# A change to a kernel

A Trainium2 kernel in raw Bass. Each change is traced through the code before it is run; then its result is given, and at the end why.

## The inputs

From the reference program:

~~~python
D_MODEL = 1024
BATCH = 1
SEQ = 512
DEPTH = 2
DEC_BATCH = 1
DEC_SEQ = 32
PAST_LEN = 512
CHUNK = 64
BAND_CHUNKS = 8
WINDOW_A = BAND_CHUNKS * CHUNK
HA = 8
DHA = 64
HB = 4
DHB = 64
HC = 4
DHC = 128
N_MEM = 256
REL_CLIP = 128
D_FF = 2816
QBLOCK = 128
D_MIX = HA * DHA + HB * 2 * DHB
D_IN = 3 * HA * DHA + 3 * HB * 2 * DHB
EPS = 1e-6
NEG_INF = -1e30
kernel_name = 'streaming_hybrid_band_diff_encoder'
_drawn_inputs = setup_inputs
def setup_inputs(seed: int = 0) -> dict:
    key = jax.random.key(seed)
    ks = jax.random.split(key, 21)
    def nrm(k, shape, scale):
        return jax.random.normal(k, shape, jnp.float32) * scale
    wa = min(WINDOW_A, PAST_LEN)
    return {
        'x_prompt': nrm(ks[0], (BATCH, SEQ, D_MODEL), 1.0),
        'x_sample': nrm(ks[1], (DEC_BATCH, DEC_SEQ, D_MODEL), 1.0),
        'mem_prompt': nrm(ks[2], (BATCH, N_MEM, D_MODEL), 1.0),
        'cache_a_k': nrm(ks[3], (DEPTH, DEC_BATCH, wa, HA, DHA), 1.0),
        'cache_a_v': nrm(ks[4], (DEPTH, DEC_BATCH, wa, HA, DHA), 1.0),
        'cache_b_k': nrm(ks[5], (DEPTH, DEC_BATCH, PAST_LEN, HB, 2, DHB), 1.0),
        'cache_b_v': nrm(ks[6], (DEPTH, DEC_BATCH, PAST_LEN, HB, 2 * DHB), 1.0),
        'cache_mem_k': nrm(ks[7], (DEPTH, DEC_BATCH, N_MEM, HC, DHC), 1.0),
        'cache_mem_v': nrm(ks[8], (DEPTH, DEC_BATCH, N_MEM, HC, DHC), 1.0),
        'norm_g': 1.0 + nrm(ks[9], (DEPTH, 8, D_MODEL), 0.05),
        'w_ffn_gu': nrm(ks[10], (DEPTH, 2, D_MODEL, 2 * D_FF), D_MODEL ** -0.5),
        'w_ffn_dn': nrm(ks[11], (DEPTH, 2, D_FF, D_MODEL), D_FF ** -0.5),
        'w_in': nrm(ks[12], (DEPTH, D_MODEL, D_IN), D_MODEL ** -0.5),
        'rel_bias': nrm(ks[13], (DEPTH, HA, 2 * REL_CLIP + 1), 0.1),
        'diff_lambda': nrm(ks[14], (DEPTH, 4, DHB), 0.1),
        'subln_g': 1.0 + nrm(ks[15], (DEPTH, 2 * DHB), 0.05),
        'w_out': nrm(ks[16], (DEPTH, D_MIX, D_MODEL), D_MIX ** -0.5),
        'mem_norm_g': 1.0 + nrm(ks[17], (DEPTH, D_MODEL), 0.05),
        'w_cq': nrm(ks[18], (DEPTH, D_MODEL, HC * DHC), D_MODEL ** -0.5),
        'w_ckv': nrm(ks[19], (DEPTH, D_MODEL, 2 * HC * DHC), D_MODEL ** -0.5),
        'w_co': nrm(ks[20], (DEPTH, HC * DHC, D_MODEL), (HC * DHC) ** -0.5),
    }
def setup_inputs(seed=0):
    import zlib
    import numpy as np
    out = dict(_drawn_inputs(seed))
    spreads = {}
    factors = {'rel_bias': 5.054}
    for name, (base, spread) in spreads.items():
        noise = np.random.default_rng([zlib.crc32(name.encode()), seed]).standard_normal(out[name].shape)
        drawn = base * np.exp(spread * noise) if base else spread * noise
        out[name] = __import__('jax').numpy.asarray(drawn.astype(out[name].dtype))
    for name, factor in factors.items():
        out[name] = (out[name] * factor).astype(out[name].dtype)
    return out
~~~

## The kernel

This version passes the check below. Parts that the changes do not touch are left out, as marked.

~~~python
import math
import numpy as np
import concourse.bass as bass
import concourse.mybir as mybir
F32 = mybir.dt.float32
F32R = mybir.dt.float32r
ACT = mybir.ActivationFunctionType
ALU = mybir.AluOpType
AX = mybir.AxisListType
DEPTH, D, DFF = 2, 1024, 2816
SEQ, SAMPLE, NMEM, PAST = 512, 32, 256, 512
T = SEQ + SAMPLE
H = T // 2
KD = D // 128
# ... lines 15 to 21 left out
GU, DN, IN, OUT, CKV, CQ, CO = 22, 8, 12, 4, 4, 2, 2
AT_IN = GU + DN
# ... lines 24 to 26 left out
AT_CO = AT_CQ + CQ
AT_FFN = [0, AT_CO + CO]
PAIRS = AT_FFN[1] + GU + DN
DNB = KF // 2
# ... lines 31 to 156 left out
def build(nc, x_prompt, x_sample, mem_prompt, cache_a_k, cache_a_v, cache_b_k, cache_b_v,
# ... lines 158 to 161 left out
    at = [(16512 + 31) // 32 * 32]
    def place(name, shape, dtype=F32, offset=None):
        size = int(np.prod(shape[1:])) * 4
        if offset is None:
            offset = at[0]
            at[0] += (size + 31) // 32 * 32
        return nc.alloc_sbuf_tensor_at(name, shape, dtype, offset=offset)
# ... lines 169 to 175 left out
    y_ffn = place("y_ffn", [128, KD, T], offset=u_lo_at)
    w_raw = place("w_raw", [128, 2, DNB * 128])
    w_hi = place("w_hi", [128, 2, DNB * 128], F32R)
    w_lo = place("w_lo", [128, 2, DNB * 128], F32R)
    square = place("square", [128, 2, T])
    sumsq = place("sumsq", [128, T])
    r_pre_at = at[0]
# ... lines 183 to 199 left out
    masktile_at = at[0]
# ... lines 201 to 208 left out
    headinv = place("headinv", [128, 4 * (NT + 1)])
    q_stack = place("q_stack", [128, 4, 2 * SAMPLE])
    dist = place("dist", [128, TABW])
    arena = at[0]
# ... lines 213 to 218 stand in the diff
    qk = place("qk", [128, 16, T])
    v_nat_at = at[0]
    v_nat = place("v_nat", [128, NT + 1, 1024])
    fresh_at = at[0]
    fresh = place("fresh", [128, 2, T])
    kc_t_at = at[0]
    kc_t = place("kc_t", [128, 4, PAST])
    kc_nat_at = at[0]
    kc_nat = place("kc_nat", [128, 2, 512])
    vc_at = at[0]
    vc = place("vc", [128, 4, 512])
    table = place("table", [128, 2, TABW])
    k_nat_at = at[0]
# ... lines 232 to 236 left out
    y_mix = place("y_mix", [128, KD, T], offset=arena)
    qc = place("qc", [128, 4, T], offset=arena + KD * T * 4)
    mem = place("mem", [128, 2, D], offset=arena + (KD + 4) * T * 4)
    m_hi = place("m_hi", [128, KD, NMEM], F32R, offset=v_nat_at)
    m_lo = place("m_lo", [128, KD, NMEM], F32R, offset=v_nat_at + KD * NMEM * 4)
    mk_t = place("mk_t", [128, 4, NMEM], offset=v_nat_at + 2 * KD * NMEM * 4)
    mv_t = place("mv_t", [128, 2, NMEM], offset=fresh_at)
    cmk_t = place("cmk_t", [128, 4, NMEM], offset=kc_t_at)
    mk_nat = place("mk_nat", [128, 2, 512], offset=kc_t_at + 4 * NMEM * 4)
    cmk_nat = place("cmk_nat", [128, 2, 512], offset=kc_nat_at)
    mv_nat = place("mv_nat", [128, 2, 512], offset=vc_at)
    cmv = place("cmv", [128, 2, 512], offset=vc_at + 4096)
    memsquare = place("memsquare", [128, D], offset=k_nat_at)
# ... lines 250 to 255 stand in the diff
    SQ = (sq_gu, sq_in, sq_cq, sq_gu)
    x_nat = place("x_nat", [128, NT + 1, D], offset=arena)
    gains_nat = place("gains_nat", [18, D], offset=arena + 24576)
    sub_nat = place("sub_nat", [DEPTH, 128], offset=arena + 28672)
    lam_in = place("lam_in", [128, DEPTH, 4, 64], offset=arena + 29696)
    lam_prod = place("lam_prod", [128, 64], offset=arena + 32768)
    lam_dot = place("lam_dot", [128, 2 * DEPTH], offset=arena + 33280)
    lam_exp = place("lam_exp", [128, 2 * DEPTH], offset=arena + 33536)
    bias_in = place("bias_in", [16, 257], offset=arena + 34816)
    bias_rev = place("bias_rev", [16, 767], offset=arena + 104448)
    masktile = place("masktile", [64, 64], offset=masktile_at)
    y_nat = place("y_nat", [128, 2, D], offset=arena)
    psum = nc.alloc_psum_tensor("psum", [128, 8, 512], F32)
# ... lines 269 to 273 left out
    w_loaded = [sem(f"w_loaded{s}") for s in range(2)]
    w_hi_ready, w_lo_ready, chunk_done = sem("w_hi_ready"), sem("w_lo_ready"), sem("chunk_done")
# ... lines 276 to 278 left out
    rev_ready, rev_stored, tab_made, tab_masked = sem("rev_ready"), sem("rev_stored"), sem("tab_made"), sem("tab_masked")
# ... lines 280 to 323 left out
    def slot_ap(slot, rows, n, start=0):
# ... lines 325 to 332 left out
    def w_blocks(ring, slot, n=8):
        return ring[:, slot, 0:n * 128]
# ... lines 335 to 353 left out
        slot = h % 4
# ... lines 355 to 367 left out
    def _(sp):
        def load(pair, slot, src, first=False, n=8):
            if not first:
                sp.wait_ge(w_hi_ready, 2 * pair + slot - 1)
                sp.wait_ge(w_lo_ready, 2 * pair + slot - 1)
                settled(sp)
            blocks = w_blocks(w_raw, slot, n).rearrange("p (k n) -> p k n", k=src.shape[1])
            sp.dma_start(blocks, src).then_inc(w_loaded[slot], 16)
# ... lines 376 to 390 left out
        def tiles(base, w, pairs, start=0):
# ... lines 392 to 395 left out
        def load_cache_keys(l, g, k):
            slot = k if g == 0 else k % 2
            if g:
                sp.wait_ge(slot_ready, l * TOTAL["use"] + CACHE_USES[k if k < 2 else 4 + k - 2] + 1)
            sp.dma_start(key_tile(slot), k_cache[g][l][bass.ds(k * 128, 128), :]).then_inc(kc_loaded[slot], 16)
        def load_table(l, h):
            if h >= 4:
                sp.wait_ge(biased, l * TOTAL["biased"] + LAST_BIASED["A", h - 4])
            sp.dma_start(prompt_table(h), tab_dram[l * 8 + h, :, 128:TABW]).then_inc(tab_loaded[h % 4], 16)
        def load_stack_table(l, g):
            if g:
                sp.wait_ge(biased, l * TOTAL["biased"] + STACKS[0]["scores"][0]["biased"] + 1)
            for j in range(STACK):
                sp.dma_start(stack_table[SAMPLE * j:SAMPLE * j + SAMPLE, :], tab_dram[l * 8 + STACK * g + j, 0:SAMPLE, 0:T]
                             ).then_inc(stack_loaded, 16)
        for s in range(2):
            load(0, s, w_gu_v[0][:, :, s * DFF:s * DFF + 128], first=True)
        for l in range(DEPTH):
            base = l * PAIRS
# ... lines 415 to 421 stand in the diff
            sp.dma_start(vc[:, :, :], v_cache[0][l].rearrange("(k p) n -> p k n", p=128)).then_inc(vc_loaded, 16)
            load_table(l, 0)
            load_table(l, 1)
            tiles(base + AT_IN, w_in_v[l], IN, 2)
            pair(base + AT_OUT, w_out_v[l], 0)
            sp.wait_ge(fresh_ready, l * 24 + 24)
            sp.wait_ge(fresh_turned, l * 16 + 16)
            sp.wait_ge(qk_kept, l * 16 + 16)
# ... lines 430 to 442 left out
            sp.wait_ge(values_done, l * TOTAL["unit"] + STACKS[1]["unit"] + 1)
            sp.dma_start(vc[:, :, :], v_cache[1][l].rearrange("(k p) n -> p k n", p=128)).then_inc(vc_loaded, 16)
            sp.wait_ge(values_done, l * TOTAL["unit"] + OWN_COUNT["unit"])
            sp.wait_ge(v_stored, l * 64 + 64)
            sp.dma_start(mem[:, :, :], mem_prompt.rearrange("b (k p) d -> p (b k) d", p=128)).then_inc(mem_loaded, 16)
            sp.dma_start(cmk_nat[:, :, :], fl(cache_mem_k)[l].rearrange("(k p) n -> p k n", p=128)).then_inc(cmk_loaded, 16)
            sp.dma_start(cmv[:, :, :], fl(cache_mem_v)[l].rearrange("(k p) n -> p k n", p=128)).then_inc(cmv_loaded, 16)
# ... lines 450 to 461 left out
    def _(pool):
# ... lines 463 to 480 left out
        pool.dma_start(rev_dram[:, 0:767], bias_rev[:, :]).then_inc(rev_stored, 16)
        pool.wait_ge(rev_stored, 16)
# ... lines 483 to 524 left out
        pool.wait_ge(k_stored, 64 * DEPTH)
        pool.wait_ge(v_stored, 64 * DEPTH)
        pool.wait_ge(mem_stored, 32 * DEPTH)
    @block.tensor
    def _(pe):
# ... lines 530 to 532 left out
        def sweeps(pair, slot, bank, inputs, blocks, first, last, half=None, hook=None):
            n = len(blocks)
            pe.wait_ge(w_hi_ready, 2 * pair + slot + 1)
            for i in range(2 * n):
                if hook and i % 3 == 0:
                    hook(i // 3)
                b, low = divmod(i, 2)
                term(w_hi, slot, b, bank, inputs(blocks[b])[low], first and i == 0, False, half)
            pe.wait_ge(w_lo_ready, 2 * pair + slot + 1)
# ... lines 542 to 547 left out
        def term(weight, slot, b, bank, xs, start, stop, half=None):
# ... lines 549 to 554 left out
        def product(slot, b, bank, xs, start, stop, half=None):
# ... lines 556 to 559 left out
        def token_sums(sums, half, bank, col):
            for i, start in enumerate(GROUPS):
                t = half * H + start
                mm = pe.matmul(psum[:, bank, col + i:col + i + 1], sums[:, t:t + 128], ones[:, 0:1], start=True, stop=True)
# ... lines 564 to 579 left out
            token_sums(sumx, 0, bank, 0)
            token_sums(sumx, 1, bank, 3).then_inc(x_norm, 1)
        def spread_x(q, half, bank):
            pe.wait_ge(x_inverse, q + 1)
# ... lines 584 to 593 stand in the diff
            def sweep(slot, half, weight, part, ks=range(KD), last=False):
                for k in ks:
                    mm = one(slot, half, weight, part, k, last)
# ... lines 597 to 638 stand in the diff
        def h_in(k):
            return h_hi[:, k, :], h_lo[:, k, :]
        def ffn(l, f):
            q = 4 * l + 3 * f
            n = 2 * l + f
            st = 3 * f
            base = l * PAIRS + AT_FFN[f]
            def tile(pair, bank, local):
                for s in range(2):
                    pe.wait_ge((gate_scaled, up_scaled)[s], n * KF + local - 1)
                    sweeps(pair, s, bank + 2 * s, u_in, range(KD), True, True).then_inc(chunk_done, 1)
            late_norms(base, q)
            sweeps(base + 1, 0, 4, u_in, range(KD), True, True).then_inc(chunk_done, 1)
# ... lines 652 to 659 left out
            sweeps(base + 1, 1, 6, u_in, range(KD), True, True, 1).then_inc(chunk_done, 1)
# ... lines 661 to 679 left out
            sweeps(pair, 0, 2, h_in, range(DNB), True, False, 1, early).then_inc(chunk_done, 1)
            sweeps(pair, 1, 2, h_in, range(DNB, KF), False, True, 1).then_inc(chunk_done, 1)
# ... lines 682 to 687 left out
        def down(l, st, n, pair, parity, m):
            if not (isinstance(m, int) and m < 2):
                pe.wait_ge(y_ready, l * Y_AT[4] + Y_AT[st] + m - 1)
            sweeps(pair, 0, 2 * parity, h_in, range(DNB), True, False).then_inc(chunk_done, 1)
            pe.wait_ge(h_lo_ready, (n + 1) * KF)
            sweeps(pair, 1, 2 * parity, h_in, range(DNB, KF), False, True).then_inc(chunk_done, 1)
        def early_out(l):
            pair = l * PAIRS + AT_OUT
            pe.wait_ge(split_lo, l * TOTAL["split"] + 4)
            for m in range(2):
# ... lines 698 to 701 left out
                pe.wait_ge(w_lo_ready, 2 * pair + m + 1)
# ... lines 703 to 708 left out
        def early_cross(l):
            pe.wait_ge(w_lo_ready, 2 * (l * PAIRS + AT_CO) + 1)
# ... lines 711 to 713 left out
        def attention(l, steps):
            for step in steps:
                for it in step["uses"]:
# ... lines 717 to 719 left out
                    if it["use"] == "cache":
# ... lines 721 to 731 left out
                        for m in range(4):
                            mm = turn(bank_ap(bank, 128, 128, m * 128), src[:, m * 128:(m + 1) * 128])
                    elif it["use"] == "out":
# ... lines 735 to 747 left out
                        for i in range(NT if stacked else NT + 1):
                            mm = turn(bank_ap(bank, 128, rows_of(i), i * 128),
                                      o_nat[0:rows_of(i), it["tile"] % 4, i, :])
                        for half in range(2 if stacked else 0):
                            j = 2 * (it["tile"] % 2) + half
                            frames = slice(SAMPLE * j, SAMPLE * j + SAMPLE)
                            mm = pe.matmul(flat[64 * half:64 * half + 64, bank * 512 + SEQ:bank * 512 + T],
                                           o_nat[frames, it["tile"], NT, 64 * half:64 * half + 64], ident[frames, frames],
                                           start=True, stop=True)
                    else:
                        mm = score(l, it, bank)
                    mm.then_inc(slot_ready, 1)
                    if it["use"] == "out" and it["tile"] >= 5:
                        late_out(l, it["tile"] - 1)
                for u in step["turn"]:
# ... lines 763 to 774 left out
                    if u["stacked"] == "new":
                        mm = turn(psum[0:SAMPLE, 4 + ub, 0:rows], p[0:rows, PAST:PAST + SAMPLE])
                    else:
                        if u["stacked"]:
                            n = PAST
                        for k in range((n + 127) // 128):
                            keys = min(128, n - k * 128)
                            mm = turn(psum[0:keys, 4 + ub, k * rows:(k + 1) * rows], p[0:rows, k * 128:k * 128 + keys])
                    mm.then_inc(turned, 1)
                for u in step["value"]:
                    ub, rows, h = u["unit"] % 2, rows_in(u), u["h"]
                    pe.wait_ge(turned_kept, l * TOTAL["turned"] + u["turned"])
                    if u["stacked"] == "new":
                        g = h // STACK
                        mm = pe.matmul(psum[:, 7 - ub, 0:256], turned_home(u)[0:SAMPLE, 0:128],
# ... lines 790 to 795 left out
                    if u["stacked"]:
                        g = h // STACK
                        pe.wait_ge(vc_loaded, l * 32 + 16)
                        for k in range(4):
                            mm = pe.matmul(psum[:, 6 + ub, 0:256], turned_home(u)[:, k * 128:(k + 1) * 128],
# ... lines 801 to 813 left out
                    for k in range(tiles):
# ... lines 815 to 822 left out
                        mm = pe.matmul(psum[0:rows, 6 + ub, 0:128],
# ... lines 824 to 826 left out
        def score(l, it, bank):
# ... lines 828 to 836 left out
            if u["stacked"]:
# ... lines 838 to 843 left out
                for half in range(2):
                    tile = h // 2 + half
                    out = flat[64 * half:64 * half + 64, bank * 512:bank * 512 + T]
                    mm = pe.matmul(out[:, PAST:T], q_stack[:, tile, :], qk[:, 4 + tile, SEQ:T], start=True, stop=True)
# ... lines 848 to 864 left out
        for k in range(KD):
            if k >= 2:
                pe.wait_ge(x_ready, k - 1)
            for i in range(NT + 1):
                mm = turn(slot_ap(k % 2, 128, rows_of(i), i * 128),
                          x_nat[0:rows_of(i), i, k * 128:(k + 1) * 128])
            mm.then_inc(x_turned, 1)
        pe.wait_ge(x_ready, KD)
        pe.wait_ge(setup_vals, 5)
        for l in range(DEPTH):
            base = l * PAIRS
            ffn(l, 0)
            def turn_fresh(g, m):
# ... lines 878 to 882 left out
                for i in range(NT + 1):
                    mm = turn(flat[0:rows_of(i), 2048 + par * 1024 + i * 128:2048 + par * 1024 + i * 128 + 128],
                              fresh[:, par, i * 128:i * 128 + rows_of(i)])
                mm.then_inc(fresh_turned, 1)
# ... lines 887 to 893 left out
            for g in range(2):
                for m in range(12):
# ... lines 896 to 899 left out
                    elif g or m >= 2:
                        sweeps(base + AT_IN + g * 6 + m // 2, m % 2, in_bank(g, m), u_in, range(KD), True, True,
                               hook=norms if (g, m) == (0, 2) else None).then_inc(chunk_done, 1)
# ... lines 903 to 911 left out
            for m in range(KD):
                if m >= 4:
                    pe.wait_ge(y_ready, y_count(l, 1, m - 2))
                if m in (5, 6):
                    pe.wait_ge(mem_normed, l * 2 + 2)
                    for k in range(4 * (m - 5), 4 * (m - 4)):
                        if k >= 4:
                            pe.wait_ge(m_lo_ready, l * 8 + k - 3)
                        for i in range(2):
                            mm = turn(psum[:, 4 + k % 4, i * 128:(i + 1) * 128], mem[:, i, k * 128:(k + 1) * 128])
                        mm.then_inc(mem_turned, 1)
                if m >= 2:
                    pe.wait_ge(w_lo_ready, 2 * (base + AT_OUT) + m + 1)
                for k in range(0 if m >= 2 else KD - 1, KD):
                    product(m % 2, k, OUT_BANK[m], u_in(k), k == 0, k == KD - 1)
                pe_last[0].then_inc(chunk_done, 1)
# ... lines 928 to 933 left out
            for m in range(KD + 1):
                if m < KD:
                    if m >= 2:
                        pe.wait_ge(kv_kept, l * 8 + m - 1)
                    sweeps(base + AT_CKV + m // 2, m % 2, m % 2, lambda k: (m_hi[:, k, :], m_lo[:, k, :]), range(KD),
                           True, True, hook=memory_norms if m == 0 else None).then_inc(chunk_done, 1)
# ... lines 940 to 942 left out
                if m >= 1:
# ... lines 944 to 948 left out
                    for i in range(2):
                        mm = turn(psum[:, 2 + t % 2, i * 128:(i + 1) * 128], src[:, i * 128:(i + 1) * 128])
                    mm.then_inc(kv_turned, 1)
# ... lines 952 to 958 left out
            for m in range(2, 4):
# ... lines 960 to 963 left out
                sweeps(base + AT_CQ + 1, m % 2, CQ_BANK[m], u_in, range(KD), True, True,
                       hook=spreads if m == 2 else None).then_inc(chunk_done, 1)
# ... lines 966 to 968 left out
            def cross_out(m, half=None):
                j, t = divmod(m, 2)
                pe.wait_ge(w_lo_ready, 2 * (base + AT_CO) + j + 1)
                for k in range(0 if m else 3, 4):
                    product(j % 2, 2 * k + t, CO_BANK[m], u_in(k), k == 0, k == 3, half)
                if t and half != 0:
                    pe_last[0].then_inc(chunk_done, 1)
# ... lines 976 to 994 left out
        for i in range(NT + 1):
            pe.wait_ge(x_ready, 32 * DEPTH + (4 if i < 2 else 8))
            if i >= 2:
                pe.wait_ge(y_kept, i - 1)
            for k in range(KD):
                mm = turn(slot_ap(i % 2, rows_of(i), 128, k * 128), x[:, k, i * 128:i * 128 + rows_of(i)])
            mm.then_inc(y_turned, 1)
    @block.scalar
    def _(act):
        def copy(out, src, scale=1.0):
            return act.activation(out, src, ACT.Copy, scale=scale)
        def cut_hi(pair, slot, first=False, n=8):
            act.wait_ge(w_loaded[slot], 16 * (pair + 1))
# ... lines 1008 to 1013 stand in the diff
            if m >= 2:
                before = (m - 2, half) if (m - 2, half) in PIECES[st] else (m - 2, None)
                act.wait_ge(y_summed, s_count(l, st, piece_of(st, *before)))
            if half is None:
                src, sq, dst = banks(bank), two(square[:, m % 2, :]), two(y[:, m, :])
            else:
                src, sq, dst = psum[:, bank + half, 0:H], square[:, m % 2, cols], y[:, m, cols]
            act.activation(sq, src, ACT.Square).then_inc(y_squared, 1)
            act.activation(dst, src, ACT.Copy, scale=gains[:, m, post:post + 1]).then_inc(y_ready, 1)
        def root_of_y(l, st, half):
            act.wait_ge(y_norm, 8 * l + 2 * st + half + 1)
            act.activation(root_y[:, 3 * half:3 * half + 3], psum[:, 4 + half, 0:3], ACT.Sqrt, bias=eps[:, :], scale=1.0 / D
                           ).then_inc(y_root, 1)
        def root_of_x(q, bank):
            act.wait_ge(x_norm, q + 1)
            act.activation(root_x[:, :], psum[:, bank, 0:6], ACT.Sqrt, bias=eps[:, :], scale=1.0 / D).then_inc(x_root, 1)
        def keep_r(q, half, bank):
            act.wait_ge(x_spread, 2 * q + half + 1)
            copy(r_pre[:, half_of(half)], psum[:, bank, 0:H]).then_inc(r_pre_kept, 1)
        def high(q, half, k, gain):
            act.wait_ge(x_ready, 8 * q + (4 * half + k // 2 + 1 if q else k + 1))
            cols = half_of(half)
            act.activation(u_hi[:, k, cols], x[:, k, cols], ACT.Copy, scale=gains[:, k, gain:gain + 1]).then_inc(u_hi_ready, 1)
        def square_x(q, half, p):
            act.wait_ge(x_ready, 8 * q + (4 * half + p + 1 if q else 2 * p + 2))
            cols = half_of(half)
# ... lines 1040 to 1052 stand in the diff
            for p in range(4):
                square_x(q, 0, p)
# ... lines 1055 to 1064 stand in the diff
            base = l * PAIRS + AT_FFN[f]
            def tile(pair, parity, local, n_next=8, first=False):
                if not first:
                    cut_hi(pair + 1, 0, n=n_next)
                act.wait_ge(gate_scaled, n * KF + local + 1)
                act.activation(gate[:, parity, :], gate[:, parity, :], ACT.Silu).then_inc(gate_silu, 1)
                if not first:
                    cut_hi(pair + 1, 1, n=n_next)
                act.wait_ge(hidden, n * KF + local + 1)
                copy(tile_of(h_hi, local), up[:, parity, :]).then_inc(h_hi_ready, 1)
# ... lines 1075 to 1079 left out
            with act.Fori(1, GU // 2 - 1) as j:
                for s in range(2):
                    tile(base + 2 * j + s, s, 2 * j + s)
            tile(base + GU - 2, 0, GU - 2)
            tile(base + GU - 1, 1, GU - 1, n_next=DNB)
            warm(ACT.Sqrt)
            for m in range(DN - 1):
                cut_hi(base + GU + m + 1, 0, n=DNB)
# ... lines 1088 to 1104 stand in the diff
                root_of_y(l, st, 1)
        def attention(l, steps, between=()):
            for t, step in enumerate(steps):
                if t in between:
                    between[t]()
                for u in step["turn"]:
# ... lines 1111 to 1115 left out
                    if u["stacked"] == "new":
                        copy(home[0:SAMPLE, 0:rows], psum[0:SAMPLE, 4 + ub, 0:rows]).then_inc(turned_kept, 1)
# ... lines 1118 to 1121 left out
                    copy(home[:, 0:full], psum[:, 4 + ub, 0:full]).then_inc(turned_kept, 1)
# ... lines 1123 to 1158 left out
        def out_high(l, it):
            tile = it["tile"]
            act.wait_ge(slot_ready, l * TOTAL["use"] + it["use_no"] + 1)
            copy(u_hi[:, tile, :], bank_ap(it["bank"], 128, T), scale=sub_gain[:, :] if tile >= 4 else 1.0).then_inc(split_hi, 1)
        def scale_table(l, h):
            act.wait_ge(biased, l * TOTAL["biased"] + (LAST_BIASED["A", 4 + h] if h < 2 else LAST_BIASED["B", h - 2]))
            copy(table[:, h % 2, :], dist[:, :], scale=-SLOPES[h]).then_inc(tab_scaled, 1)
# ... lines 1166 to 1171 left out
        act.wait_ge(lam_dots, 2 * DEPTH)
# ... lines 1173 to 1175 left out
        for half in range(2):
# ... lines 1177 to 1182 left out
        for l in range(DEPTH):
# ... lines 1184 to 1186 left out
            for g in range(2):
                for m in range(12):
# ... lines 1189 to 1194 left out
                    if m < 8:
                        act.wait_ge(fresh_ready, l * 24 + g * 12 + m + 1)
                        copy(qk[:, g * 8 + m, :], fresh[:, m % 2, :], scale=0.125 if m < 4 else 1.0).then_inc(qk_kept, 1)
# ... lines 1198 to 1203 left out
            for m in range(KD):
# ... lines 1205 to 1212 left out
                if m in (5, 6):
                    for k in range(4 * (m - 5), 4 * (m - 4)):
                        act.wait_ge(mem_turned, l * 8 + k + 1)
                        act.activation(m_hi[:, k, :], psum[:, 4 + k % 4, 0:NMEM], ACT.Copy, scale=gains[:, k, 9:10]).then_inc(m_hi_ready, 1)
                act.wait_ge(chunk_done, 2 * (base + AT_OUT) + m + 1)
# ... lines 1218 to 1221 left out
            def keep_memory(t):
                act.wait_ge(kv_turned, l * 8 + t + 1)
                dst = (mk_nat if t < 4 else mv_nat)[:, :, (t % 4) * 128:(t % 4 + 1) * 128]
                copy(dst, psum[:, 2 + t % 2, 0:NMEM].rearrange("p (i n) -> p i n", i=2)).then_inc(kv_nat, 1)
# ... lines 1226 to 1244 left out
            crossed = base + AT_CO
            def keep_cross(p):
                m, half = CO_PIECES[p]
                if half is None or half == 1:
                    if m % 2:
                        act.wait_ge(chunk_done, 2 * crossed + m // 2 + 1)
                    else:
                        act.wait_ge(cross_tile, l * 8 + (m // 2 + 1 if half is None else 6 + (m - 4) // 2 + 1))
# ... lines 1253 to 1255 left out
            for j in range(2):
                keep_cross(2 * j)
                keep_cross(2 * j + 1)
# ... lines 1259 to 1272 stand in the diff
            act.wait_ge(y_kept, i + 1)
            dst = y_prompt[0, i * 128:(i + 1) * 128, :] if i < NT else y_sample[0]
            act.dma_start(dst, y_nat[0:rows_of(i), i % 2, :]).then_inc(y_stored[i % 2], 16)
# ... lines 1276 to 1278 left out
    def _(dve):
        def stt(out, a, scalar, b, op0, op1):
            return dve.scalar_tensor_tensor(out=out, in0=a, scalar=scalar, in1=b, op0=op0, op1=op1)
        def cut_lo(pair, slot, n=8):
# ... lines 1283 to 1288 stand in the diff
                return
            cols = half_of(half)
            dve.wait_ge(y_squared, y_count(l, st, p))
# ... lines 1292 to 1295 left out
        def recip_y(l, st, half):
            dve.wait_ge(y_root, 8 * l + 2 * st + half + 1)
            dve.reciprocal(inv_y[:, 3 * half:3 * half + 3], root_y[:, 3 * half:3 * half + 3]).then_inc(y_inverse, 1)
        def low(q, half, k, gain):
            cols = half_of(half)
            dve.wait_ge(u_hi_ready, 16 * q + 8 * half + k + 1)
            stt(u_lo[:, k, cols], x[:, k, cols], gains[:, k, gain:gain + 1], u_hi[:, k, cols].bitcast(F32),
                ALU.mult, ALU.subtract).then_inc(u_lo_ready, 1)
        def update_half(l, st, y, half, gain, between=None, later=None):
            q = 4 * l + st + 1
            cols = half_of(half)
            r = psum[:, R_BANK + half, 0:H].rearrange("p (o n) -> p o n", o=1).broadcast_to([128, 2, H])
            dve.wait_ge(y_spread, 8 * l + 2 * st + half + 1)
            for p in range(4):
                part = y[:, 2 * p:2 * p + 2, cols]
                dve.tensor_tensor(part, part, r, ALU.mult).then_inc(y_normed, 1)
                dve.wait_ge(y_normed, 8 * (q - 1) + 4 * half + p + 1)
                into = x[:, 2 * p:2 * p + 2, cols]
# ... lines 1314 to 1325 stand in the diff
            dve.wait_ge(x_squared, 8 * q + 4 * half + 4)
            dve.tensor_tensor(s[:, 0:4, cols], s[:, 0:4, cols], s[:, 4:8, cols], ALU.add).then_inc(x_summed, 1)
        def sum_x(q, half):
# ... lines 1329 to 1333 left out
            dve.wait_ge(x_summed, n + 2)
            dve.tensor_tensor(sumx[:, cols], s[:, 0, cols], s[:, 1, cols], ALU.add).then_inc(x_summed, 1)
        def inverse_x(q):
# ... lines 1337 to 1344 stand in the diff
            cut_lo(pair + 1, 1)
        def ffn(l, f, gain):
            q, n = 4 * l + 3 * f, 2 * l + f
            st = 3 * f
            base = l * PAIRS + AT_FFN[f]
            def tile(pair, parity, local, n_next=8, first=False):
                dve.wait_ge(chunk_done, 2 * pair + 1)
# ... lines 1352 to 1355 left out
                if not first:
                    cut_lo(pair + 1, 0, n_next)
                dve.wait_ge(chunk_done, 2 * pair + 2)
# ... lines 1359 to 1365 left out
                dve.tensor_tensor(tile_of(h_lo, local), up[:, parity, :], tile_of(h_hi, local).bitcast(F32),
                                  ALU.subtract).then_inc(h_lo_ready, 1)
# ... lines 1368 to 1371 left out
            with dve.Fori(1, GU // 2 - 1) as j:
                for s in range(2):
                    tile(base + 2 * j + s, s, 2 * j + s)
            tile(base + GU - 2, 0, GU - 2)
            tile(base + GU - 1, 1, GU - 1, n_next=DNB)
            for m in range(DN - 1):
                cut_lo(base + GU + m + 1, 0, DNB)
                add_y(l, st, m)
# ... lines 1380 to 1397 stand in the diff
        def attention(l, steps, between=()):
            for t, step in enumerate(steps):
                if t in between:
                    between[t]()
# ... lines 1402 to 1417 left out
        def out_low(l, it):
# ... lines 1419 to 1422 left out
            if tile >= 4:
                stt(u_lo[:, tile, :], src, sub_gain[:, :], high, ALU.mult, ALU.subtract).then_inc(split_lo, 1)
            else:
                dve.tensor_tensor(u_lo[:, tile, :], src, high, ALU.subtract).then_inc(split_lo, 1)
# ... lines 1427 to 1450 left out
        def combine(l, u):
            s0, s1 = (it["score"] for it in u["scores"])
            first, second = (probs_at(it) for it in u["scores"])
# ... lines 1454 to 1516 left out
        for n in range(DEPTH):
            stt(neglam_all[:, n:n + 1], lam_exp[:, 2 * n + 1:2 * n + 2], LAM_INIT[n],
                lam_exp[:, 2 * n:2 * n + 1], ALU.subtract, ALU.subtract).then_inc(setup_vals, 1)
        dve.wait_ge(setup_t, 1)
        dve.tensor_copy(gains_all[:, :, :], psum[:, 4, 0:KD * 18].rearrange("p (k n) -> p k n", k=KD)).then_inc(setup_vals, 1)
# ... lines 1522 to 1531 left out
        for half in range(2):
# ... lines 1533 to 1535 left out
        for l in range(DEPTH):
# ... lines 1537 to 1548 left out
            for g in range(2):
                for m in range(12):
# ... lines 1551 to 1554 left out
                    dve.wait_ge(chunk_done, 2 * (base + AT_IN) + w + 1)
# ... lines 1556 to 1581 left out
            for m in range(KD):
                if m in (5, 6):
                    for k in range(4 * (m - 5), 4 * (m - 4)):
                        dve.wait_ge(m_hi_ready, l * 8 + k + 1)
                        stt(m_lo[:, k, :], psum[:, 4 + k % 4, 0:NMEM], gains[:, k, 9:10], m_hi[:, k, :].bitcast(F32),
                            ALU.mult, ALU.subtract).then_inc(m_lo_ready, 1)
# ... lines 1588 to 1595 left out
            def memory_copy(m):
                if m < KD:
                    dve.wait_ge(chunk_done, 2 * (base + AT_CKV) + m + 1)
# ... lines 1599 to 1601 left out
                    dve.tensor_copy(dst, psum[:, m % 2, 0:NMEM]).then_inc(kv_kept, 1)
# ... lines 1603 to 1625 left out
            cut_lo(base + AT_CQ + 1, 1)
            inverse_x(q)
            dve.wait_ge(r_pre_kept, 2 * q + 2)
            for m in range(4):
                dve.wait_ge(chunk_done, 2 * (base + AT_CQ) + m + 1)
                stt(two(qc[:, m, :]), banks(CQ_BANK[m]), 128 ** -0.5, two(r_pre[:, :]), ALU.mult, ALU.mult).then_inc(qc_ready, 1)
            attention(l, CROSS, {7: lambda: cut_lo(base + AT_CQ + 2, 0), 10: lambda: cut_lo(base + AT_CQ + 2, 1)})
            crossed = base + AT_CO
            add_y(l, 2, 1)
            cut_lo(crossed + 1, 0)
            add_y(l, 2, 2)
            add_y(l, 2, 3)
# ... lines 1638 to 1656 stand in the diff
            late_sums(q + 1, crossed + 2)
            ffn(l, 1, 8)
        for i in range(NT + 1):
            dve.wait_ge(y_turned, i + 1)
# ... lines 1661 to 1667 left out
_OUTS = [(1, SEQ, D), (1, SAMPLE, D), (DEPTH, 1, SEQ, 8, 64), (DEPTH, 1, SEQ, 8, 64),
# ... lines 1669 to 1686 left out
~~~

## The check

Each version is built for the chip and then run in the instruction-level simulator with its race detector on. The run must end, and the outputs must be finite and agree with the reference within bounds. A version can fail by a data race, a semaphore race, a deadlock, NaN or inf, wrong values, a read of memory that it has not written, or a refusal by the build. The simulator fills memory that was never written with NaN and refuses most reads of bytes that still belong to an earlier tile.

## Change 1, to the kernel above

~~~diff
--- before.py
+++ after.py
@@ -213,6 +213,7 @@
     h_hi = place("h_hi", [128, KF, T], F32R)
     h_lo_at = at[0]
     h_lo = place("h_lo", [128, KF, T], F32R)
+    gate_at = at[0]
     gate = place("gate", [128, 2, T])
     up = place("up", [128, 2, T])
     at[0] = arena
@@ -250,6 +251,9 @@
     headsquare = place("headsquare", [128, 128], offset=fresh_at)
     kc_more = place("kc_more", [128, 2, 512], offset=o_nat_at + 2 * (NT + 1) * 128 * 4)
     stack_table = place("stack_table", [128, T], offset=r_pre_at)
+    first_hi = [place(f"first_hi{i}", [128, 1024], F32R, offset=gate_at + 8192 * i) for i in range(2)]
+    first_lo = [place("first_lo0", [128, 1024], F32R, offset=gate_at + 4096),
+                place("first_lo1", [128, 1024], F32R, offset=r_pre_at)]
     sq_gu = place("sq_gu", [128, KD, T], offset=h_lo_at + 14 * T * 4)
     sq_in = place("sq_in", [128, KD, T], offset=arena + 8 * T * 4)
     sq_cq = place("sq_cq", [128, KD, T], offset=k_nat_at)
@@ -415,7 +419,7 @@
             ffn(l, 0)
             pair(base + AT_IN, w_in_v[l], 0)
             pair(base + AT_IN, w_in_v[l], 1)
-            sp.wait_ge(chunk_done, (l * PAIRS + AT_IN) * 2)
+            sp.wait_ge(chunk_done, (l * PAIRS + AT_IN) * 2 + 2)
             sp.wait_ge(tab_masked, 16)
             for k in range(4):
                 load_cache_keys(l, 0, k)
@@ -584,10 +588,14 @@
             spread(inv_x, 3 * half, bank).then_inc(x_spread, 1)
         def first_chunks(pair, q, norm_late=None, spread_late=None, second=2):
             fresh = {(slot, half) for slot in range(2) for half in range(2)}
+            def weights(slot, low, k):
+                if norm_late:
+                    return (first_hi, first_lo)[low][slot][:, k * 128:(k + 1) * 128]
+                return (w_hi, w_lo)[low][:, slot, k * 128:(k + 1) * 128]
             def one(slot, half, weight, part, k, last=False):
                 u = (u_hi, u_lo)[part]
                 pe.wait_ge((u_hi_ready, u_lo_ready)[part], 16 * q + 8 * half + k + 1)
-                mm = pe.matmul(psum[:, (0, second)[slot] + half, 0:H], weight[:, slot, k * 128:(k + 1) * 128],
+                mm = pe.matmul(psum[:, (0, second)[slot] + half, 0:H], weights(slot, weight, k),
                                u[:, k, half * H:half * H + H], start=(slot, half) in fresh, stop=last and k == KD - 1)
                 fresh.discard((slot, half))
                 return mm
@@ -597,42 +605,39 @@
                 return mm
             pe.wait_ge(w_hi_ready, 2 * pair + 1)
             if norm_late:
-                sweep(0, 0, w_hi, 0, range(4))
+                sweep(0, 0, 0, 0, range(4))
                 pe.wait_ge(w_lo_ready, 2 * pair + 1)
-                sweep(0, 0, w_lo, 0, range(4))
+                sweep(0, 0, 1, 0, range(4))
                 norm_late()
-                sweep(0, 0, w_hi, 0, range(4, 6))
-                sweep(0, 0, w_lo, 0, range(4, 6))
+                sweep(0, 0, 0, 0, range(4, KD))
+                spread_late()
+                sweep(0, 0, 1, 0, range(4, KD))
                 pe.wait_ge(w_hi_ready, 2 * pair + 2)
-                sweep(1, 0, w_hi, 0, range(6))
-                sweep(0, 0, w_hi, 0, range(6, KD))
-                sweep(0, 0, w_lo, 0, range(6, KD))
-                sweep(1, 0, w_hi, 0, range(6, KD))
-                spread_late()
+                sweep(1, 0, 0, 0)
                 pe.wait_ge(w_lo_ready, 2 * pair + 2)
-                sweep(1, 0, w_lo, 0)
-                sweep(0, 0, w_hi, 1, last=True)
-                sweep(1, 0, w_hi, 1, last=True)
+                sweep(1, 0, 1, 0)
+                sweep(0, 0, 0, 1, last=True)
+                sweep(1, 0, 0, 1, last=True)
                 for k in range(KD):
                     for slot in range(2):
-                        one(slot, 1, w_hi, 0, k)
-                        one(slot, 1, w_lo, 0, k)
+                        one(slot, 1, 0, 0, k)
+                        one(slot, 1, 1, 0, k)
                 for slot in range(2):
-                    sweep(slot, 1, w_hi, 1, last=True).then_inc(chunk_done, 1)
+                    sweep(slot, 1, 0, 1, last=True).then_inc(chunk_done, 1)
             else:
-                sweep(0, 0, w_hi, 0)
+                sweep(0, 0, 0, 0)
                 pe.wait_ge(w_lo_ready, 2 * pair + 1)
-                sweep(0, 0, w_lo, 0)
+                sweep(0, 0, 1, 0)
                 pe.wait_ge(w_hi_ready, 2 * pair + 2)
-                sweep(1, 0, w_hi, 0)
+                sweep(1, 0, 0, 0)
                 pe.wait_ge(w_lo_ready, 2 * pair + 2)
-                sweep(1, 0, w_lo, 0)
+                sweep(1, 0, 1, 0)
                 for slot in range(2):
-                    sweep(slot, 1, w_hi, 0)
-                    sweep(slot, 1, w_lo, 0)
+                    sweep(slot, 1, 0, 0)
+                    sweep(slot, 1, 1, 0)
                 for slot in range(2):
                     for half in range(2):
-                        mm = sweep(slot, half, w_hi, 1, last=True)
+                        mm = sweep(slot, half, 0, 1, last=True)
                     mm.then_inc(chunk_done, 1)
         def u_in(k):
             return u_hi[:, k, :], u_lo[:, k, :]
@@ -1008,6 +1013,13 @@
             if not first:
                 act.wait_ge(chunk_done, 2 * pair + slot - 1)
             copy(w_blocks(w_hi, slot, n), w_blocks(w_raw, slot, n)).then_inc(w_hi_ready, 1)
+        def cut_first_hi(pair, slot):
+            act.wait_ge(w_loaded[slot], 16 * (pair + 1))
+            copy(first_hi[slot][:, :], w_blocks(w_raw, slot, 8)).then_inc(w_hi_ready, 1)
+        def cut_second_hi(pair, slot):
+            act.wait_ge(w_loaded[slot], 16 * (pair + 1))
+            act.wait_ge(chunk_done, 2 * (pair - 2) + slot + 1)
+            copy(w_blocks(w_hi, slot, 8), w_blocks(w_raw, slot, 8)).then_inc(w_hi_ready, 1)
         def keep_y(y, l, st, p, post, bank):
             m, half = PIECES[st][p]
             cols = half_of(half)
@@ -1040,13 +1052,12 @@
             act.activation(SQ[q % 4][:, 2 * p:2 * p + 2, cols], x[:, 2 * p:2 * p + 2, cols], ACT.Square).then_inc(x_squared, 1)
         def warm(function):
             act.activation(warmed[:, :], eps[:, :], function).then_inc(warm_done, 1)
-        def early_half(q, gain, keep_late, root_late, cut_second):
-            for k in range(4):
+        def early_half(q, gain, ahead, keep_late, root_late):
+            for k in range(ahead):
                 high(q, 0, k, gain)
             keep_late()
-            for k in range(4, 6):
+            for k in range(ahead, 6):
                 high(q, 0, k, gain)
-            cut_second()
             root_late()
             for k in range(6, KD):
                 high(q, 0, k, gain)
@@ -1055,10 +1066,10 @@
         def late_half(q, gain, pair):
             for k in range(KD):
                 high(q, 1, k, gain)
+            cut_second_hi(pair + 1, 0)
+            cut_second_hi(pair + 1, 1)
             for p in range(4):
                 square_x(q, 1, p)
-            cut_hi(pair + 1, 0)
-            cut_hi(pair + 1, 1)
         def ffn(l, f, post, gain):
             q, n = 4 * l + 3 * f, 2 * l + f
             st = 3 * f
@@ -1088,17 +1099,20 @@
                 act.wait_ge(chunk_done, 2 * (base + GU + m) + 2)
                 keep_y(y_ffn, l, st, m, post, 2 * (m % 2))
                 cut_hi(base + GU + m + 1, 1, n=DNB)
+            after = base + GU + DN
+            more = l + 1 < DEPTH or f == 0
+            if more:
+                cut_first_hi(after, 0)
             act.wait_ge(half_done, n + 1)
             keep_y(y_ffn, l, st, 7, post, 2)
+            if more:
+                cut_first_hi(after, 1)
             root_of_y(l, st, 0)
-            after = base + GU + DN
-            more = l + 1 < DEPTH or f == 0
             def keep_late():
                 act.wait_ge(chunk_done, 2 * after)
                 keep_y(y_ffn, l, st, 8, post, 2)
             if more:
-                cut_hi(after, 0)
-                early_half(q + 1, gain, keep_late, lambda: root_of_y(l, st, 1), lambda: cut_hi(after, 1))
+                early_half(q + 1, gain, 6, keep_late, lambda: root_of_y(l, st, 1))
                 late_half(q + 1, gain, after)
             else:
                 keep_late()
@@ -1259,14 +1273,16 @@
                 cut_hi(crossed + 1, j)
             for p in range(4, 8):
                 keep_cross(p)
+                if p == 5:
+                    cut_first_hi(crossed + 2, 0)
+            cut_first_hi(crossed + 2, 1)
             root_of_y(l, 2, 0)
             keep_cross(8)
             keep_cross(9)
-            cut_hi(crossed + 2, 0)
             def keep_late():
                 keep_cross(10)
                 keep_cross(11)
-            early_half(q + 1, 6, keep_late, lambda: root_of_y(l, 2, 1), lambda: cut_hi(crossed + 2, 1))
+            early_half(q + 1, 6, 4, keep_late, lambda: root_of_y(l, 2, 1))
             late_half(q + 1, 6, crossed + 2)
             ffn(l, 1, 7, 8)
         for i in range(NT + 1):
@@ -1283,6 +1299,10 @@
             dve.wait_ge(w_hi_ready, 2 * pair + slot + 1)
             dve.tensor_tensor(w_blocks(w_lo, slot, n), w_blocks(w_raw, slot, n),
                               w_blocks(w_hi, slot, n).bitcast(F32), ALU.subtract).then_inc(w_lo_ready, 1)
+        def cut_first_lo(pair, slot):
+            dve.wait_ge(w_hi_ready, 2 * pair + slot + 1)
+            dve.tensor_tensor(first_lo[slot][:, :], w_blocks(w_raw, slot, 8), first_hi[slot][:, :].bitcast(F32),
+                              ALU.subtract).then_inc(w_lo_ready, 1)
         def add_y(l, st, p):
             m, half = PIECES[st][p]
             if m == 0:
@@ -1314,12 +1334,13 @@
                 dve.tensor_tensor(into, part, into, ALU.add).then_inc(x_ready, 1)
                 if between:
                     between(p)
-            if later:
-                later()
             if gain is not None:
                 dve.wait_ge(x_ready, 8 * q + 4 * half + 4)
-                for k in range(KD):
+            for k in range(KD):
+                if gain is not None:
                     low(q, half, k, gain)
+                if later:
+                    later(k)
         def fold_x(q, half):
             cols = half_of(half)
             s = SQ[q % 4]
@@ -1337,8 +1358,10 @@
             dve.wait_ge(x_root, q + 1)
             dve.reciprocal(inv_x[:, :], root_x[:, :]).then_inc(x_inverse, 1)
         def late_sums(q, pair):
+            cut_lo(pair + 1, 0)
             fold_x(q, 0)
-            cut_lo(pair + 1, 0)
+            if q:
+                dve.wait_ge(chunk_done, 2 * pair + 2)
             sum_x(q, 0)
             fold_x(q, 1)
             sum_x(q, 1)
@@ -1380,18 +1403,18 @@
                 cut_lo(base + GU + m + 1, 1, DNB)
             after = base + GU + DN
             more = l + 1 < DEPTH or f == 0
+            if more:
+                cut_first_lo(after, 0)
             add_y(l, st, 7)
             recip_y(l, st, 0)
-            def between(p):
-                if p == 1 and more:
-                    cut_lo(after, 0)
-                if p == 2:
+            if more:
+                cut_first_lo(after, 1)
+            def later(k):
+                if k == 2:
                     add_y(l, st, 8)
-            def later():
-                if more:
-                    cut_lo(after, 1)
-                recip_y(l, st, 1)
-            update_half(l, st, y_ffn, 0, gain if more else None, between, later)
+                if k == 4:
+                    recip_y(l, st, 1)
+            update_half(l, st, y_ffn, 0, gain if more else None, later=later)
             update_half(l, st, y_ffn, 1, gain if more else None)
             if more:
                 late_sums(q + 1, after)
@@ -1638,19 +1661,20 @@
             cut_lo(crossed + 1, 1)
             for p in range(4, 8):
                 add_y(l, 2, p)
+                if p == 5:
+                    cut_first_lo(crossed + 2, 0)
             recip_y(l, 2, 0)
+            cut_first_lo(crossed + 2, 1)
             def between(p):
                 if p == 0:
                     add_y(l, 2, 8)
                     add_y(l, 2, 9)
-                if p == 1:
-                    cut_lo(crossed + 2, 0)
                 if p == 2:
                     add_y(l, 2, 10)
                     add_y(l, 2, 11)
-            def later():
-                cut_lo(crossed + 2, 1)
-                recip_y(l, 2, 1)
+            def later(k):
+                if k == 2:
+                    recip_y(l, 2, 1)
             update_half(l, 2, y_mix, 0, 6, between, later)
             update_half(l, 2, y_mix, 1, 6)
             dve.wait_ge(mem_stored, l * 32 + 32)
~~~

### Trace

1. The hunks, in diff order.
 - Layout: `gate_at`; `first_hi0/1` at `gate_at` and `gate_at + 8192`, `first_lo0` at `gate_at + 4096`, `first_lo1` at `r_pre_at`, 4096 bytes per partition each.
 - SP: the wait before cache loads becomes `chunk_done` `AT_IN * 2 + 2`.
 - PE `first_chunks`: weights come from `first_*` when `norm_late` is given; sweeps and `spread_late` reordered.
 - ACT: `cut_first_hi`, `cut_second_hi`, `early_half(ahead)`, `late_half`, the ffn and cross tails.
 - DVE: `cut_first_lo`, `later(k)`, `late_sums` with a `chunk_done` wait, the ffn and cross tails.

2. Bytes. The arena starts at `h_hi`, the line after `arena = at[0]`. `h_hi` is 22·544·4 = 47872, and `h_lo` the same, so `gate_at` = arena+95744. `gate` and `up` are 4352 each and end at arena+104448. `first_hi0` is 95744–99840, `first_lo0` 99840–103936, `first_hi1` 103936–108032. `first_hi1` runs 3584 bytes past `up`. `bias_rev` is `[16, 767]` at arena+104448, so 104448–107516 on partitions 0–15. The overlap is certain; its order is followed in step 9.

3. `first_lo1` covers `r_pre_at`+0..4096, while `r_pre` is `[128, T]`, 2176 bytes. What are the other 1920? The placements there are left out. `sumx`, used as `sumx[:, cols]`, would fit, and the new `if q: dve.wait_ge(chunk_done, 2 * pair + 2)` before `sum_x(q, 0)` protects exactly such a neighbour. `r_pre` is rewritten by `keep_r` only after `x_spread`, which follows those sums. Its visible readers, such as the `qc` products, are on DVE, and `cut_first_lo` follows them through its wait for `w_hi_ready`. No printed line shows damage.

4. Counters, ffn(0,0), `after` = 30. `cut_first_hi(30, 0)` waits `w_loaded[0] >= 496`. SP's load of pair 30 slot 0 needs `w_hi_ready` and `w_lo_ready` 59, given by the cuts of pair 29 slot 0. Slot 1 needs 60, given by pair 29 slot 1 at m = DN−2. Increments stay in order 61, 62, then 63, 64 from `cut_second_hi(31, s)`. That cut waits `chunk_done` 2·29+s+1, the last use of ring slot s, because pair 30 no longer reads the ring. `cut_lo(31, s)` follows through `w_hi_ready`. These close.

5. Can the ffn tail lock? ACT issues high 0–5 of half 0, then `keep_late`, then the root, then 6 and 7. DVE runs low 0–2 and `add_y(8)`, which needs `y_squared` from `keep_late`; that waits for `chunk_done` 60, from the down product. PE needs only u_hi 0–3 and the first cuts before `norm_late`. Then the root runs, DVE at k = 4 takes the reciprocal, and PE sweeps hi 4–7 and enters `spread_late`. No cycle. With `more` false, `later(2)` and `later(4)` still run.

6. Cross tail, `ahead` = 4. DVE's `between(2)` needs pieces 10 and 11, which ACT keeps after high 0–3; those need x parts 0 and 1, added before `between(2)`. `later(2)` needs the root, after high 4 and 5, which need part 2, already added. PE reaches `norm_late` on u_hi 0–3. Bank 0 cannot start earlier than ACT's keeps 8 and 9, since `one` waits for `u_hi_ready`, issued after them; slot 1 follows `norm_late` and `spread_late`. Closed.

7. `late_sums` now waits for both chunks of the first pair. PE needs for them u_hi and u_lo of both halves, both made before `late_sums` or by ACT alone, and cuts made earlier. SP's stronger wait stands after the loads of pairs 30 and 31, and chunk 62 needs no later load. No deadlock.

8. Reuse of `gate` and `up`. ACT waits `hidden` for local 21 before the last h_hi copy, so `gate` is read out before `first_hi0`. `up` is read last for `h_lo`; PE waits `h_lo_ready` `(n + 1) * KF`, then ACT waits down chunks before `first_hi1`. DVE's `first_lo0` waits for `w_hi_ready` from the `first_hi0` copy, which ACT makes after its waits for down chunks, so after the h_lo work. In the next ffn, tile 0 writes `gate[0]` and `up[0]` after both first chunks, for which `late_sums` has waited; of `gate` and `up`, `up[1]` alone touches `first_hi1`. `sq_gu` ends at 78336+17408 = 95744, exactly at `gate_at`. Cache tiles are held by the new SP wait. These close.

9. Is the read of `bias_rev` ordered before the first write of `first_hi1`? The reader is `pool.dma_start(rev_dram[:, 0:767], bias_rev[:, :]).then_inc(rev_stored, 16)`. The printed waiter is `pool.wait_ge(rev_stored, 16)`, on the pool alone. From there the chain goes by the table semaphores to SP's `sp.wait_ge(tab_masked, 16)`. That wait stands after `sp.wait_ge(chunk_done, (l * PAIRS + AT_IN) * 2 + 2)`, so for l = 0 after chunk 62. Chunk 62 itself needs `first_hi1`. SP's wait therefore orders only what comes after the write.

10. Forward from the writer: `cut_first_hi(30, 1)` waits `w_loaded[1]`; ACT has also waited for `half_done`, `chunk_done`, `y_summed`, `hidden`. Their producers are SP loads, PE and DVE. SP's loads of pairs up to 30 stand before the `tab_masked` wait. `rev_ready` runs toward the pool and gives no order back. Each engine has its own instruction stream and synchronizes only through semaphores, as the Trainium skill states in its architecture overview, so elapsed ffn time does not count as order.

11. Is there a hidden acknowledgement? Bodies of `settled`, the pool's setup and ACT's setup are left out, so one cannot be excluded. The old placement at arena+104448, the first byte past `up`, let ffn 0 run without touching the DMA's source; the attention tiles that come later sit behind `tab_masked`. `first_hi1` now crosses that boundary on partitions 0–15, bytes 104448–107516. In practice the DMA has long finished, so values would come out right; a detector judging by order alone would still see a read and a write with nothing between.

12. Ranking. The counters, the deadlock paths and the PSUM banks close. The two weak points are `first_lo1` over the neighbour of `r_pre`, which the new wait appears to cover, and `first_hi1` over `bias_rev`, for which no printed semaphore leads from the pool's DMA to ACT. The second would be met first, at the end of ffn(0,0). The forecast is a data race on SBUF, with a real chance of passing if an unprinted wait orders the pair.

Verdict before the run: it fails with a data race (chance of passing: 45 in 100).

### Result

The version failed with a data race.

~~~text
RaceCondition: Single-core race (core 0)
WRITE(first_hi1_120) without proper synchronization with prior op READ(bias_rev_134) that updates rev_stored to 16, but this WRITE only waited on rev_stored >= 0. The prior op is SDMA packets on SWDGE queue 0 (qPoolDynamic) engines 0,1,2,3,4,5,6,7,8,9,10,11,12,13,14,15 (#5 on engine 0).
Prior Instruction I-854 :  PL DMACopy wait:S[rev_ready]>=2 out=[dt.float32@bias_rev_dram_set:[[768, 16], [1, 767]]] in=[dt.float32@bias_rev_134_set:[[767, 16], [1, 767]]] queue=qPoolDynamic mode=Copy oob_is_err=True cce_op=AluOpType.bypass single_packet=False ant_dge_precooked=False  update:S[rev_stored]+=16
Current Instruction I-14671 : ACT Activation wait:S[w_loaded1]>=496 out=[dt.float32r@first_hi1_120_set:[[1024, 128], [1, 1024]]] in=[dt.float32@w_raw_55_set+1408:[[2816, 128], [1, 1024]], 0, 1, 0] func=ActivationFunctionType.Copy  update:S[w_hi_ready]++1
~~~

## Trying a fix

Step 9 found this: the pool's DMA I-854 reads `bias_rev` and raises `rev_stored` to 16, while ACT's I-14671 writes `first_hi1` with `rev_stored >= 0`. ACT needs that count before its first write, so `cut_first_hi`, the common path, takes the wait.

~~~diff
--- before.py
+++ after.py
@@ -1016,4 +1016,5 @@
         def cut_first_hi(pair, slot):
             act.wait_ge(w_loaded[slot], 16 * (pair + 1))
+            act.wait_ge(rev_stored, 16)
             copy(first_hi[slot][:, :], w_blocks(w_raw, slot, 8)).then_inc(w_hi_ready, 1)
         def cut_second_hi(pair, slot):
~~~

The count of 16 means the whole source was read, so the copy into `first_hi1` is ordered after it. The printed pool DMA waits only for `rev_ready`, likely raised in setup, so no cycle should form, and later passes find the count reached. No space total changes. The remaining risk is a second race hidden by the first, above all `first_lo1`, which runs 1920 bytes past `r_pre` over placements that are not printed. Chance of passing: 80 in 100.

The patched version passed the check.

The run confirms that `act.wait_ge(rev_stored, 16)` orders the pair; the patched version was not run on a chip. The patch cures the fault and keeps the whole change. Slot 0 takes the wait too, although `first_hi0` ends at arena+99840, below `bias_rev`; so the copy into `first_hi0` gives up any overlap with the pool's DMA. A wait for slot 1 alone is another place for the repair. That setup raises `rev_ready` was a guess at left-out lines. The instruction numbers and the `rev_stored >= 0` come from the message; step 9 found only the pair and the missing order.

## Why change 1 failed

Engines synchronize only through semaphores, as the architecture overview states, and the Trainium skill's DMA page adds that only the full 16 means the transfer is complete. Before the change `gate` and `up` ended exactly where `bias_rev` begins, so ffn(0, 0) did not reach it. Now `first_hi1` does, and ACT writes it with no wait that leads back to the pool's DMA. On a chip nothing orders the pair either, but a whole FFN lies between them, so actual corruption is improbable; it was not tried on a chip.

The trace in hindsight. Step 9, with the bytes of step 2, decided it. The message settles the doubt of step 11: no unprinted acknowledgement ordered the pair. Step 3 rested on left-out placements beside `r_pre`; the patched version keeps `first_lo1` there and passed, so that second doubt was no fault under the simulator. The same pass shows no deadlock from the reordering weighed in steps 4 to 7.

To carry over. When a new buffer is laid over old ones, add up its end in bytes against every fixed offset beyond, setup tiles included, and find the chain of waits that orders every earlier access of those bytes, a DMA's read included, before the first new write.
